# A change to a kernel

A Trainium2 kernel in Tile. Each change is traced through the code before it is run; then its result is given, and at the end why.

## The inputs

From the reference program:

~~~python
D_MODEL = 1024
BATCH = 1
SEQ = 512
DEPTH = 1
PLE_DIM = 256
MIX_WIDTH = D_MODEL
ATTN_WIDTH = MIX_WIDTH // 2
CONV_WIDTH = MIX_WIDTH - ATTN_WIDTH
V_DIM = 64
NOPE_DIM = 64
ROPE_DIM = 32
N_ATTN_HEADS = ATTN_WIDTH // V_DIM
Q_RANK = D_MODEL // 4
KV_RANK = D_MODEL // 4
N_CONV_GROUPS = 8
CONV_K = 3
IN_COLS = Q_RANK + KV_RANK + ROPE_DIM + 3 * CONV_WIDTH
D_FF = ((8 * D_MODEL // 3 + 255) // 256) * 256
ROPE_THETA = 10000.0
Q_BLOCK = 128
EPS = 1e-6
DEPTH_2 = 2
CHUNK = 64
N_MIXERS = 2
RET_HEADS = 4
RET_DK = D_MODEL // RET_HEADS
RET_DV = 2 * RET_DK
RET_QK = RET_HEADS * RET_DK
RET_VW = RET_HEADS * RET_DV
ROPE_BASE = 10000.0
ATT_HEADS = 16
ATT_DH = D_MODEL // ATT_HEADS
PAST_CHUNKS = 8
BAND_PAST = PAST_CHUNKS * CHUNK
BAND = (PAST_CHUNKS + 1) * CHUNK
MAX_REL = 256
REL_TABLE = MAX_REL + CHUNK
D_FF_2 = 4 * D_MODEL
_drawn_inputs = setup_inputs
def setup_inputs(seed=0):
    out = dict(first_inputs(seed))
    for name, value in second_inputs(seed + 1).items():
        if name != "x":
            out[name + "_2"] = value
    return out
def setup_inputs(seed=0):
    import zlib
    import numpy as np
    out = dict(_drawn_inputs(seed))
    spreads = {}
    factors = {'ple_norm': 3.065,
     'mix_norm_g_2': 4.024,
     'ret_gn_g_2': 8.0,
     'att_rel_bias_2': 8.0,
     'mlp_norm_g_2': 3.259}
    for name, (base, spread) in spreads.items():
        noise = np.random.default_rng([zlib.crc32(name.encode()), seed]).standard_normal(out[name].shape)
        drawn = base * np.exp(spread * noise) if base else spread * noise
        out[name] = __import__('jax').numpy.asarray(drawn.astype(out[name].dtype))
    for name, factor in factors.items():
        out[name] = (out[name] * factor).astype(out[name].dtype)
    return out
~~~

## The kernel

This version passes the check below. Parts that the changes do not touch are left out, as marked.

~~~python
from contextlib import ExitStack
import concourse.bass as bass
import concourse.tile as tile
from concourse import mybir
from concourse._compat import with_exitstack
F32 = mybir.dt.float32
F32R = mybir.dt.float32r
I32 = mybir.dt.int32
AF = mybir.ActivationFunctionType
ALU = mybir.AluOpType
AX = mybir.AxisListType
P = 128
T = 512
NT = T // P
D = 1024
KT = D // P
EPS = 1e-6
HW = 80
N_E = (19, 11)
W_OUT = (8, 2, 2, 13, 13)
DOWN = (12, 1, 3, 10, 12)
HC = 100
HE = 60
HT = 30
PER = (14, 10, 6)
OUT = (6, 6)
LAT = (6, 6, 12, 6, 5, 8, 2)
HID = (0, 9)
N_RET = (8, 5)
N_MLP = ((9, 8), (14, 6))
N_CH = (14, 12)
GG = (6, 7, 6)
FIN = (5, 8)
CO = (4, 11)
IDLE = 8
PER2 = (10,) * 8 + (13, 10, 9) + (10,) * 5 + (3,)
BIG = 1.0e30
MAGIC = 12582912.0
INV2PI = (0.15911865234375, 3.628432750701904e-05, 6.4192136051133275e-09, 1.4246381851990009e-12)
GAINS = [
    ("mix_pre", 8), ("q_norm", 2), ("kv_norm", 2), ("conv_w", 12), ("attn_gn", 4), ("conv_gn", 4),
    ("mix_post", 8), ("ffn_pre", 8), ("ffn_post", 8), ("ple", 8), ("mix0", 8), ("mix1", 8),
    ("ret_gn", 16), ("mlp0", 8), ("mlp1", 8), ("final", 8),
]
GOFF = {}
_n = 0
for _name, _cnt in GAINS:
    GOFF[_name] = _n
    _n += _cnt
NGAIN = _n
@with_exitstack
def kernel_body(
    ctx: ExitStack,
    tc: tile.TileContext,
    xT, pT, pos, gains, ident_c, trig_c, causal_c, rope_c, decay_c, strips,
    w_lat, w_in, w_uqk, w_uv, w_oa, w_oc, w_gu, w_gate, w_up, w_down, w_ple_proj, w_pg, w_ple_gate,
    r_qkg, r_v, r_out, a_qk, a_v, a_out, m_w1, m_w2,
    outT,
):
    nc = tc.nc
    act, dve, pe, sp = nc.scalar, nc.vector, nc.tensor, nc.sync
    const = ctx.enter_context(tc.tile_pool(name="const", bufs=1))
    wpool = ctx.enter_context(tc.tile_pool(name="wpool", bufs=3))
    ppool = ctx.enter_context(tc.tile_pool(name="ppool", bufs=22))
    tpool = ctx.enter_context(tc.tile_pool(name="tpool", bufs=8))
    spool = ctx.enter_context(tc.tile_pool(name="spool", bufs=2))
    dpool = ctx.enter_context(tc.tile_pool(name="dpool", bufs=1, space=bass.MemoryType.DRAM))
    psum = ctx.enter_context(tc.tile_pool(name="psum", bufs=8, space=bass.MemoryType.PSUM))
    ctx.enter_context(tc.manual_schedule(engines={mybir.EngineType.PE}))
    def pair():
        return ppool.tile([P, 2, T], F32R, tag="p", name="pair")
    def tmp(dt=F32):
        return tpool.tile([P, T], dt, tag="t", name="tmp")
    def bank(n=T):
        return psum.tile([P, n], F32, tag="b", name="bank")
    def small(n=NT, dt=F32, tag="sm"):
        return spool.tile([P, n], dt, tag=tag, name="small", bufs=12 if tag == "sm" else 4)
    def f32(ap):
        return ap.bitcast(F32)
    def g_(name, i):
        c = GOFF[name] + i
        return gn[:, c:c + 1]
    def mul(out, a, b):
        dve.tensor_tensor(out=out, in0=a, in1=b, op=ALU.mult)
    def add(out, a, b):
        dve.tensor_tensor(out=out, in0=a, in1=b, op=ALU.add)
    def sub(out, a, b):
        dve.tensor_tensor(out=out, in0=a, in1=b, op=ALU.subtract)
    def copy(out, a):
        act.activation(out, a, AF.Copy)
    def split(dst, src, rows=slice(0, P)):
        copy(dst[rows, 0, :], src[rows, :])
        sub(dst[rows, 1, :], src[rows, :], f32(dst[rows, 0, :]))
    def split_gain(src, gain, dst=None, tok=slice(0, T)):
        dst = pair() if dst is None else dst
        act.activation(dst[:, 0, tok], src[:, tok], AF.Copy, scale=gain)
        dve.scalar_tensor_tensor(out=dst[:, 1, tok], in0=src[:, tok], scalar=gain, in1=f32(dst[:, 0, tok]),
                                 op0=ALU.mult, op1=ALU.subtract)
        return dst
    def apply_norm(dst, src, gain, r):
        dve.scalar_tensor_tensor(out=dst, in0=src, scalar=gain, in1=r, op0=ALU.mult, op1=ALU.mult)
    def weight_tiles(pool=None):
        raw = wpool.tile([P, 8 * P], F32, tag="wr", name="wr")
        return [raw] + [(pool or wpool).tile([P, 8 * P], F32R, tag=t, name=t) for t in ("wh", "wl")]
    def load_weights(t, src, c):
        raw, hi, lo = t
        sp.dma_start(raw[:, c], src[:, c])
        with tc.high_priority(offset=HW):
            copy(hi[:, c], raw[:, c])
            sub(lo[:, c], raw[:, c], f32(hi[:, c]))
    def weights(src, n=8 * P):
        t = weight_tiles()
        load_weights(t, src, slice(0, n))
        return t[1:]
    def rows(src, mt, k0=0, nk=8):
        return src[mt * P:(mt + 1) * P, k0 * P:(k0 + nk) * P]
    def mm3(out, ah, al, bh, bl, start, stop):
        pe.matmul(out, lhsT=ah, rhs=bh, start=start, stop=False)
        pe.matmul(out, lhsT=al, rhs=bh, start=False, stop=False)
        pe.matmul(out, lhsT=ah, rhs=bl, start=False, stop=stop)
    ALL = slice(0, T)
    HALVES = (slice(0, T // 2), slice(T // 2, T))
    def units(out, w, cols, acts, start=True, stop=True, tok=ALL):
        hi, lo = w
        n = len(acts)
        for i, (c, a) in enumerate(zip(cols, acts)):
            mm3(out[:, tok], hi[:, c:c + P], lo[:, c:c + P], a[:, 0, tok], a[:, 1, tok],
                start and i == 0, stop and i == n - 1)
            if i < n - 1:
                yield
# ... lines 131 to 150 left out
            w = loaded[kk]
            for k in range(2):
                a = acts[2 * kk + k]
                for m in range(4):
                    c = slice(k * T + m * P, k * T + (m + 1) * P)
                    mm3(outs[m][:, tok], w[0][:, c], w[1][:, c], a[:, 0, tok], a[:, 1, tok],
                        kk + k == 0, kk == KT // 2 - 1 and k == 1)
                    yield
    def units_tok(outs, src, r0, acts):
        nk = len(acts)
        for kk in range(nk // 2):
            w = weights(src[(r0 + kk) * P:(r0 + kk + 1) * P, :])
            for t in range(NT):
                ts = slice(t * P, (t + 1) * P)
                for k in range(2):
                    a = acts[2 * kk + k]
                    c = slice(k * T, (k + 1) * T)
                    mm3(outs[t], a[:, 0, ts], a[:, 1, ts], w[0][:, c], w[1][:, c],
                        kk + k == 0, 2 * kk + k == nk - 1)
                    if 2 * kk + k < nk - 1 or t < NT - 1:
                        yield
    def pull(gen, n):
        for _ in range(n):
            next(gen, None)
    def drain(gen):
        for _ in gen:
            pass
    K8 = [k * P for k in range(KT)]
    class Norm:
        def __init__(self, n, t0=0, nt=NT, acc=None):
            self.n, self.nt = n, nt
            self.tok = slice(t0 * P, (t0 + nt) * P)
            self.acc, self.r, self.col = acc, None, None
            self.eps = acc is not None
            self.waiting = []
        def square(self, src):
            w = self.nt * P
            if self.acc is None:
                self.acc = tmp()[:, :w]
                act.activation(self.acc, src, AF.Square)
            else:
                t = tmp()[:, :w]
                act.activation(t, src, AF.Square)
                if self.eps:
                    add(self.acc, self.acc, t)
                else:
                    dve.scalar_tensor_tensor(out=self.acc, in0=self.acc, scalar=self.n * EPS / P, in1=t,
                                             op0=ALU.add, op1=ALU.add)
                    self.eps = True
        def column(self):
            ps = bank()
            for t in range(self.nt):
                ts = slice(t * P, (t + 1) * P)
                pe.transpose(ps[:, ts], self.acc[:, ts], ident)
            with tc.high_priority(offset=HC):
                self.root(ps)
        def root(self, ps):
            s, u, y, z, w = (small(dt=d, tag=g)[:, :self.nt] for d, g in
                             ((F32, "sm"), (F32, "sm"), (I32, "smi"), (F32, "sm"), (F32, "sm")))
            stt, n = dve.scalar_tensor_tensor, self.n
# ... lines 211 to 220 left out
            stt(out=w, in0=u, scalar=5.0, in1=z, op0=ALU.add, op1=ALU.mult)
            self.col = w
        def spread(self, sbuf=True):
            ps = bank()[:, :self.nt * P]
            for t in range(self.nt):
                pe.transpose(ps[:, t * P:(t + 1) * P], self.col[:, t:t + 1].to_broadcast([P, P]), ident)
            self.r = ps
            if sbuf:
                self.r = spool.tile([P, T], F32, tag="rb", name="rb", bufs=3)
                with tc.high_priority(offset=HC):
                    copy(self.r, ps)
            for f in self.waiting:
                f()
        def then(self, f):
            if self.r is None:
                self.waiting.append(f)
            else:
                f()
        def run(self, gen, a=10, b=8):
            pull(gen, a)
            self.column()
            pull(gen, b)
            self.spread()
    class SplitNorm:
        def __init__(self, n):
            self.whole = Norm(n)
        def square(self, src):
            self.whole.square(src)
        def fold(self):
            acc = self.whole.acc
            self.halves = [Norm(self.whole.n, t, 2, acc[:, t * P:(t + 2) * P]) for t in (0, 2)]
    class Head:
        def __init__(self, qp, kp, rws, strip, scale, vps, c, done, on_act=False, stacked=0):
            self.on_act, self.stacked = on_act, stacked
            self.qp, self.kp, self.rws, self.strip, self.scale = qp, kp, rws, strip, scale
            self.vps, self.c, self.done = vps, c, done
            self.mx, self.sm, self.rs = small(), small(), small()
            self.s = {}
            self.pt = None
        def scores(self, i):
# ... lines 261 to 271 left out
            dve.tensor_tensor_reduce(out=s[:, :n], in0=ps[:, :n], in1=self.strip[:, T - n:T], scale=-self.scale,
                                     scalar=3.0e38, op0=ALU.add, op1=ALU.min, accum_out=self.mx[:, col])
            act.activation(s[:, :n], s[:, :n], AF.Exp, bias=self.mx[:, col], scale=-1.0,
                           accum_out=self.sm[:, col])
            dve.reciprocal(self.rs[:, col], self.sm[:, col])
            if self.on_act:
                act.activation(s[:, :n], s[:, :n], AF.Copy, scale=self.rs[:, col])
            else:
                dve.tensor_scalar(s[:, :n], s[:, :n], self.rs[:, col], None, ALU.mult)
        def turn(self, i, ptp):
            if self.pt is None:
                self.pt = [ptp.tile([P, 13 * P], F32R, tag=f"pt{e}", name="pt") for e in range(2)]
# ... lines 284 to 293 left out
        def pv(self):
            po = bank()
            for j in range(NT):
                v = self.vps[j][:, self.c:self.c + P]
                ks = slice(4 * j * P, (3 * j + NT) * P)
                both = (po[:, j * P:], v, self.pt[0][:, ks])
                one = (po[:64, j * P:], v[:, :64], self.pt[1][:, ks])
                for o, a, b in (both, one) if j < NT - 1 else (one, both):
                    pe.matmul(o, lhsT=a, rhs=b, start=j == 0 and a is v, stop=j == NT - 1 and a is v)
            self.done(po)
    def join(dst, po):
        t = tmp()
        copy(t[:64, :], po[64:, :])
        add(dst, po[:64, :], t[:64, :])
    def value_tile(pool, ps, col=None):
        if pool is None:
            v = pair().rearrange("p e t -> p (e t)")
        else:
            v = pool.tile([P, 2 * T], F32R, tag="v", name="v", bufs=4)
        v4 = v.rearrange("p (h e d) -> p h e d", e=2, d=64)
        s3 = ps.rearrange("p (h d) -> p h d", d=64)
        if col is None:
            copy(v4[:, :, 0, :], s3)
            sub(v4[:, :, 1, :], s3, f32(v4[:, :, 0, :]))
        else:
            act.activation(v4[:, :, 0, :], s3, AF.Copy, scale=col)
            dve.scalar_tensor_tensor(out=v4[:, :, 1, :], in0=s3, scalar=col, in1=f32(v4[:, :, 0, :]),
                                     op0=ALU.mult, op1=ALU.subtract)
        return v
    def attention(n, head, fill, per, ptp, last, ahead=lambda h: None):
        prev = None
        for h in range(n + 1):
# ... lines 326 to 333 left out
                prev.pv()
            if cur:
                pull(fill, 1)
                cur.scores(1)
                cur.scores(0)
                if h + 1 < n:
                    ahead(h + 1)
                pull(fill, per(h) - 5)
                cur.turn(3, ptp)
                pull(fill, 1)
                cur.turn(2, ptp)
                pull(fill, 1)
                cur.turn(1, ptp)
                cur.turn(0, ptp)
            prev = cur
    gn = const.tile([P, NGAIN], F32, name="gn", tag="gn")
    xs = []
    for kt in range(KT):
        t = const.tile([P, T], F32, name=f"x{kt}", tag=f"x{kt}")
        xs.append(t)
    act.dma_start(gn, gains)
    act.dma_start(xs[0], xT[:P, :])
    warm = small(1)
    dve.memset(warm, 0.0)
    copy(warm, warm)
    idle = wpool.tile([P, 8 * P], F32R, tag="wl", name="idle")
    dve.memset(f32(idle[:, :T]), 0.0)
    zero = bank()
    for _ in range(IDLE):
        pe.matmul(zero, lhsT=idle[:, :P], rhs=idle[:, :T], start=True, stop=True)
    ident = const.tile([P, P], F32, name="ident", tag="ident")
    pp, es, n_e, es_t = [], [], Norm(D), []
    def embed_load():
        for k in range(2):
            pr = pair()
            raw = tmp()
            act.dma_start(raw, pT[k * P:(k + 1) * P, :])
            split(pr, raw)
            pp.append(pr)
    def embed(n):
        for mt in range(len(es), len(es) + n):
            if mt % 2 == 0:
                w = weights(w_ple_proj[(mt // 4) * P:(mt // 4 + 1) * P, mt % 4 * 2 * P:(mt % 4 + 2) * 2 * P], 4 * P)
            ps = bank()
            yield from units(ps, w, K8[:2] if mt % 2 == 0 else K8[2:4], pp)
            y = f32(es_t[mt // 2][:, mt % 2, :])
            with tc.high_priority(offset=HE):
                copy(y, ps)
            es.append(y)
            if mt >= 6:
                n_e.square(y)
            yield
    ys, ys_t, mixed = [], [], []
    n_post = SplitNorm(D)
    with tc.tile_pool(name="m1", bufs=1) as m1, tc.tile_pool(name="pt1", bufs=1) as ptp:
        tcst = m1.tile([P, 1], F32, name="tcst", tag="tcst")
        posi = m1.tile([P, 64], I32, name="posi", tag="posi")
        causal = m1.tile([P, T], F32, name="causal", tag="causal")
        n_x = Norm(D)
        hn = []
        def first_in(kt):
            if kt > 0:
                sp.dma_start(xs[kt], xT[kt * P:(kt + 1) * P, :])
            if kt == 3:
                sp.dma_start(tcst, trig_c)
                sp.dma_start(posi, pos)
                sp.dma_start(ident, ident_c)
            if kt == KT - 1:
                sp.dma_start(causal, causal_c)
            return split_gain(xs[kt], g_("mix_pre", kt))
        lat_ps = [bank() for _ in range(4)]
        drain(units4(lat_ps, w_lat, hn, first_in))
        for kt in range(KT):
            n_x.square(xs[kt])
        trig = m1.tile([P, T], F32, name="trig", tag="trig")
        def angles():
            posf, ang, k_, fr, acc, al = (m1.tile([P, 64], F32, name=f"a{i}", tag=f"a{i}") for i in range(6))
            ah = m1.tile([P, 64], F32R, name="ah", tag="ah")
            sc = m1.tile([P, 3, 64], F32, name="sc", tag="sc")
# ... lines 413 to 426 left out
            for i, off in enumerate((0.25, 0.5, 0.0)):
# ... lines 428 to 430 left out
                sub(sc[:, i, :], fr, k_)
            act.activation(sc, sc, AF.Sin, scale=6.2831850)
            hbm = dpool.tile([8, 16, 3, 64], F32, name="hbm", tag="hbm")
            nc.gpsimd.dma_start(hbm.rearrange("b f i n -> (b f) i n"), sc)
# ... lines 435 to 439 left out
        keys = [[pair(), pair()] for _ in range(2)]
        krs, conv, late, vps = [], [], [], []
        n_conv = Norm(512)
        def rotated_keys(i):
            for e, rw in enumerate((slice(64, 128), slice(0, 64))):
                split(keys[i][e], krs[0], rw)
        def first_fill():
            w = weights(rows(w_in, 0))
            ps = bank()
            yield from units(ps, w, K8, hn)
            def key_rope(ps=ps):
                z, z2 = tmp(), tmp()
                kr = m1.tile([P, T], F32, name="kr", tag="kr")
                mul(z, ps, n_x.r)
                mul(z, z, trig)
                copy(z2[0:32, :], z[32:64, :])
                add(kr[0:32, :], z[0:32, :], z2[0:32, :])
                for r0 in (32, 64, 96):
                    copy(kr[r0:r0 + 32, :], kr[0:32, :])
                krs.append(kr)
                rotated_keys(0)
            late.append(key_rope)
            yield
            for c in range(4):
                zz = []
                for part in (1, 2, 0):
                    w = weights(rows(w_in, 1 + 4 * part + c))
                    ps = bank()
                    yield from units(ps, w, K8, hn)
                    def gate(ps=ps, part=part, c=c, zz=zz):
                        if part == 1:
                            zz.append(tmp())
                            copy(zz[0], ps)
                        elif part == 2:
                            u = zz[0]
                            mul(u, ps, u)
                            mul(u, u, r_sq)
                            y = m1.tile([P, T], F32, name=f"conv{c}", tag=f"conv{c}")
                            conv.append(y)
                            dve.tensor_scalar(y, u, g_("conv_w", c), None, ALU.mult)
                            for k in (1, 2):
                                dve.scalar_tensor_tensor(out=y[:, k:], in0=u[:, :T - k],
                                                         scalar=g_("conv_w", 4 * k + c), in1=y[:, k:],
                                                         op0=ALU.mult, op1=ALU.add)
                        else:
                            y = conv[c]
                            mul(y, ps, y)
                            mul(y, y, n_x.r)
                            n_conv.square(y)
                    if vps:
                        gate()
                    else:
                        late.append(gate)
                    yield
        fill = first_fill()
        lat = {}
        n_lat = [Norm(256), Norm(256)]
        zs = []
        def latents():
            for m in range(4):
                z = tmp()
                mul(z, lat_ps[m], n_x.r)
                n_lat[m // 2].square(z)
                zs.append(z)
        n_x.then(latents)
        n_x.run(fill, *LAT[:2])
        pull(fill, LAT[2])
        n_lat[0].column()
        n_lat[1].column()
        pull(fill, LAT[3])
        for i in (1, 0):
            n_lat[i].spread()
            nm = ("q_norm", "kv_norm")[i]
            lat[nm] = []
            for j in range(2):
                t = tmp()
                apply_norm(t, zs[2 * i + j], g_(nm, j), n_lat[i].r)
                pr = pair()
                split(pr, t)
                lat[nm].append(pr)
        r_sq = m1.tile([P, T], F32, name="r_sq", tag="r_sq")
# ... lines 521 to 523 left out
        att = [m1.tile([P, T], F32, name=f"att{i}", tag=f"att{i}") for i in range(4)]
# ... lines 525 to 527 left out
        def project(h):
            if h == 2:
                rotated_keys(1)
            if h % 2 == 0:
                wq[0] = weights(w_uqk[(h // 2) * P:(h // 2 + 1) * P, :], 6 * P)
                ps = bank()
                yield from units(ps, wq[0], K8[:2], lat["kv_norm"])
                for e in range(2):
                    rw = slice(64 * e, 64 * e + 64)
                    k = keys[h // 2 % 2][e]
                    copy(k[rw, 0, :], ps[rw, :])
                    sub(k[rw, 1, :], ps[rw, :], f32(k[rw, 0, :]))
                yield
            ps = bank()
            yield from units(ps, wq[0], K8[2:4] if h % 2 == 0 else K8[4:6], lat["q_norm"])
            raw = tmp()
            nope, turned = (slice(0, 64), slice(64, 128))[::1 if h % 2 == 0 else -1]
            copy(raw[nope, :], ps[nope, :])
            mul(raw[turned, :], ps[turned, :], trig[turned, :])
            qs[h] = pair()
            split(qs[h], raw)
            yield
        def conv_out():
            for mt in range(KT):
                if mt % 2 == 0:
                    w = weights(rows(w_oc, mt // 2))
                    ys_t.append(pair())
                ps = bank()
                yield from units(ps, w, K8[mt % 2 * 4:mt % 2 * 4 + 4], mixed)
                ys.append(f32(ys_t[-1][:, mt % 2, :]))
                n_conv.then(lambda y=ys[-1], ps=ps: mul(y, ps, n_conv.r))
                yield
        def mixer_fill():
            for h in range(1, 7):
                yield from project(h)
                if h == 6:
                    embed_load()
                for _ in range(left * h // 6 - left * (h - 1) // 6):
                    next(fill, None)
                    yield
            yield from fill
            es_t.append(pair())
            for c in range(4):
                mixed.append(split_gain(conv[c], g_("conv_gn", c)))
            yield from project(7)
            yield from embed(2)
            co = conv_out()
            for _ in range(CO[0]):
                next(co)
                yield
            n_conv.column()
            for _ in range(CO[1]):
                next(co)
                yield
            n_conv.spread()
            yield from co
        def mla_head(h):
            def done(po):
                join(att[h // 2][64 * (h % 2):64 * (h % 2) + 64, :], po)
                if h % 2:
                    n_att.square(att[h // 2])
            return Head(qs.pop(h), keys[h // 2 % 2][h % 2], slice(0, P), causal, 96 ** -0.5, vps, h * P, done, True)
        first = project(0)
        pull(first, 2)
        banks = [bank() for _ in range(NT)]
        values = units_tok(banks, w_uv, 0, lat["kv_norm"])
        pull(values, LAT[6])
        drain(first)
        drain(values)
        vps += [value_tile(None, ps) for ps in banks]
        for f in late:
            f()
        pull(fill, LAT[5])
        left = 13 * KT - sum(LAT[:6])
        mf = mixer_fill()
        per = [left * (h + 1) // 6 - left * h // 6 + 2 + h % 2 * 2 for h in range(6)]
        attention(8, mla_head, mf, lambda h: per[h] if h < 6 else PER[h - 6], ptp, PER[2])
        pull(mf, OUT[0])
        n_att.column()
        drain(mf)
        heads = []
        for i in range(4):
            heads.append(split_gain(att[i], g_("attn_gn", i)))
        def out_unit(mt, ps, w, tok):
            yield from units(ps, w, K8[mt % 2 * 4:mt % 2 * 4 + 4], heads, tok=tok)
            def evacuate():
                y, t = ys[mt][:, tok], tmp()[:, tok]
                mul(t, ps[:, tok], n_att.r[:, tok])
                add(y, y, t)
                (n_post if tok == ALL else n_post.halves[HALVES.index(tok)]).square(y)
            n_att.then(evacuate)
            yield
        def att_out():
            for mt in range(5):
                if mt % 2 == 0:
                    w = weights(rows(w_oa, mt // 2))
                yield from out_unit(mt, bank(), w, ALL)
            ws = [w] + [weights(rows(w_oa, 3))] * 2
            ps3 = [bank() for _ in ws]
            n_post.fold()
            for tok in HALVES:
                for k in range(3):
                    yield from out_unit(5 + k, ps3[k], ws[k], tok)
        out = att_out()
        pull(out, OUT[1])
        n_att.spread()
        pull(out, 32 + W_OUT[0] - OUT[1])
        n_post.halves[0].column()
        drain(out)
    ff = tc.tile_pool(name="ff", bufs=3, reuse_waits="tile")
    ffp = ff.__enter__()
    def post_norm_add(norm, ys, gname, nxt):
        tok = norm.tok
        for mt in range(KT):
            t = tmp()
            apply_norm(t[:, tok], ys[mt][:, tok], g_(gname, mt), norm.r)
            add(xs[mt][:, tok], xs[mt][:, tok], t[:, tok])
            nxt(mt, tok)
    def boundary(norm, ys, gname, nxt, fill, counts, src, acts, loaded):
# ... lines 647 to 657 left out
        post_norm_add(b, ys, gname, nxt)
        drain(first)
        drain(fill)
        return banks, units4(banks, src, acts, loaded=loaded, tok=b.tok)
    es_t += [pair(), pair()]
    hn = [pair() for _ in range(KT)]
    def ffn_in(mt, tok):
        split_gain(xs[mt], g_("ffn_pre", mt), hn[mt], tok)
    w4 = load4(w_gu, 1, pool=ffp)
    banks, rest = boundary(n_post, ys, "mix_post", ffn_in, embed(4), W_OUT, w_gu, hn, w4)
    n_x = Norm(D)
    for mt in range(KT):
        n_x.square(xs[mt])
    drain(rest)
    accs = []
    n_post = SplitNorm(D)
    for y in es:
        n_e.square(y)
    def hidden(hid, pg, pu):
        tg, tu = tmp(), tmp()
        mul(tg, pg, n_x.r)
        act.activation(tg, tg, AF.Silu)
        mul(tu, pu, n_x.r)
        mul(tu, tu, tg)
        pr = pair()
        split(pr, tu)
        hid.append(pr)
    def hidden_group(hid, tiles):
        for i in tiles:
            ps = []
            for src in (w_gate, w_up):
                w = weights(rows(src, i))
                ps.append(bank())
                yield from units(ps[-1], w, K8, hn)
                if src is w_up:
                    n_x.then(lambda ps=ps: hidden(hid, *ps))
                yield
    h0 = 0
    for nh in (8, 8, 6):
        hid = []
        if h0 == 0:
            for i in range(2):
                n_x.then(lambda i=i: hidden(hid, banks[i], banks[2 + i]))
            gen = hidden_group(hid, range(2, nh))
            n_x.run(gen, *HID)
            drain(gen)
        else:
            drain(hidden_group(hid, range(h0, h0 + nh)))
        last = h0 + nh == 22
        for mt in range(KT - 3 if last else KT):
            w = weights(rows(w_down, mt, h0, nh), nh * P)
            ps = bank()
            drain(units(ps, w, K8[:nh], hid))
            if h0 == 0:
                y = ffp.tile([P, T], F32, name=f"f{mt}", tag=f"f{mt}", bufs=1)
# ... lines 713 to 718 left out
        if last:
            ws = [weights(rows(w_down, mt, h0, nh), nh * P) for mt in range(KT - 3, KT)]
            ps3 = [bank() for _ in ws]
            n_post.fold()
            def down_last(norm):
                tok = norm.tok
                for mt in range(KT - 3, KT):
                    w, ps = ws[mt - KT + 3], ps3[mt - KT + 3]
                    yield from units(ps, w, K8[:nh], hid, tok=tok)
                    add(accs[mt][:, tok], accs[mt][:, tok], ps[:, tok])
                    norm.square(accs[mt][:, tok])
                    yield
            drain(down_last(n_post.halves[0]))
            second = down_last(n_post.halves[1])
            pull(second, DOWN[0])
            n_post.halves[0].column()
            drain(second)
        h0 += nh
    es_t.append(pair())
    hx = [pair() for _ in range(KT)]
    def ple_in(mt, tok):
        copy(hx[mt][:, 0, tok], xs[mt][:, tok])
        sub(hx[mt][:, 1, tok], xs[mt][:, tok], f32(hx[mt][:, 0, tok]))
    w4 = load4(w_pg, 1, pool=ffp)
    banks, rest = boundary(n_post, accs, "ffn_post", ple_in, embed(2), DOWN, w_pg, hx, w4)
    def embed_add(ps, mt):
        t = tmp()
        act.activation(t, ps, AF.Sigmoid)
        mul(t, t, es[mt])
        add(xs[mt], xs[mt], t)
    class Next:
        def __init__(self, gname):
            self.gname, self.norm, self.hn = gname, Norm(D), [None] * KT
        def take(self, mt):
            self.hn[mt] = split_gain(xs[mt], g_(self.gname, mt))
            self.norm.square(xs[mt])
    nx = Next("mix0")
    n_e.run(rest, *N_E)
    for mt in range(KT):
        apply_norm(es[mt], es[mt], g_("ple", mt), n_e.r)
    drain(rest)
    for mt in range(KT):
        if mt >= 4:
            w = weights(rows(w_ple_gate, mt - 4))
            banks.append(bank())
            drain(units(banks[mt], w, K8, hx))
        embed_add(banks[mt], mt)
        if mt > 0:
            nx.take(mt - 1)
    nx.take(KT - 1)
    ff.__exit__(None, None, None)
    def mlp(i, now, nxt):
        norm, hn = now.norm, now.hn
        def square_relu(hid, ps):
            t = tmp()
            mul(t, ps, norm.r)
            dve.scalar_tensor_tensor(out=t, in0=t, scalar=0.0, in1=t, op0=ALU.max, op1=ALU.mult)
            pr = pair()
            split(pr, t)
            hid.append(pr)
        def group(hid, grp):
            if grp == 0:
                two = [(bank(), weights(rows(m_w1, i * 32 + j))) for j in range(2)]
                parts = [units(ps, w, K8, hn) for ps, w in two]
                for _ in range(2 * KT - 2):
                    next(parts[_ % 2])
                    yield
                for (ps, _), part in zip(two, parts):
                    drain(part)
                    norm.then(lambda ps=ps: square_relu(hid, ps))
                    yield
            for j in range(2 if grp == 0 else 0, 8):
                w = weights(rows(m_w1, i * 32 + grp * 8 + j))
                ps = bank()
                yield from units(ps, w, K8, hn)
                norm.then(lambda ps=ps: square_relu(hid, ps))
                yield
        for grp in range(4):
            hid = []
            gen = group(hid, grp)
            if grp == 0:
                norm.run(gen, *N_MLP[i])
            drain(gen)
            ends = grp == 3 and nxt is None
            for mt in range(KT - 3 if ends else KT):
                w = weights(rows(m_w2, i * KT + mt, grp * 8))
                ps = bank()
                drain(units(ps, w, K8, hid))
                add(xs[mt], xs[mt], ps)
                if ends:
                    final.square(xs[mt])
                elif grp == 3:
                    nxt.take(mt)
            if ends:
                finish(hid, [weights(rows(m_w2, i * KT + mt, grp * 8)) for mt in range(KT - 3, KT)])
    final = SplitNorm(D)
    def finish(hid, ws):
        ps3 = [bank() for _ in ws]
        def product(norm):
            tok = norm.tok
            for w, ps, x in zip(ws, ps3, xs[KT - 3:]):
                yield from units(ps, w, K8, hid, tok=tok)
                add(x[:, tok], x[:, tok], ps[:, tok])
                norm.square(x[:, tok])
                yield
        def output(norm, out):
# ... lines 825 to 830 left out
            for mt in range(KT):
                o = out[mt // 2][:, mt % 2, tok]
                if norm is a:
                    apply_norm(o, xs[mt][:, tok], g_("final", mt), norm.r)
                elif mt in (5, 7):
                    nc.gpsimd.tensor_tensor(out=o, in0=o, in1=r, op=ALU.mult)
                else:
                    mul(o, o, rows_)
                if mt % 2:
                    dst = outT[(mt - 1) * P:(mt + 1) * P, tok].rearrange("(e p) t -> p e t", e=2)
                    (sp, act)[mt // 2 % 2].dma_start(dst, out[mt // 2][:, :, tok])
        final.fold()
        a, b = final.halves
        drain(product(a))
        second = product(b)
        pull(second, FIN[0])
# ... lines 847 to 849 left out
        output(a, out)
        drain(second)
        b.column()
        for mt in range(KT):
            act.activation(out[mt // 2][:, mt % 2, b.tok], xs[mt][:, b.tok], AF.Copy, scale=g_("final", mt))
        output(b, out)
    with tc.tile_pool(name="m2", bufs=1, reuse_waits="tile") as m2:
        cs = []
        for i in range(2):
            t = m2.tile([P, T], F32, name=f"rc{i}", tag=f"rc{i}")
            act.dma_start(t, rope_c[i * P:(i + 1) * P, :])
            cs.append(t)
        norm, hn = nx.norm, nx.hn
        norm.then(lambda: [mul(t, t, norm.r) for t in cs])
        qks, decs = {}, {}
        def query_key(h):
            decs[h] = m2.tile([P, T], F32, name="dec", tag="dec", bufs=2)
            act.dma_start(decs[h], decay_c[h * P:(h + 1) * P, :])
            qks[h] = []
            for base in (0, 8):
                ps = []
                def turn(ps=ps):
                    t1, t2, t3 = tmp(), tmp(), tmp()
                    mul(t1, ps[0], cs[0])
                    mul(t2, ps[1], cs[1])
                    sub(t1, t1, t2)
                    mul(t2, ps[0], cs[1])
                    mul(t3, ps[1], cs[0])
                    add(t2, t2, t3)
                    for t in (t1, t2):
                        pr = pair()
                        split(pr, t)
                        qks[h].append(pr)
                for e in range(2):
                    w = weights(rows(r_qkg, base + 2 * h + e))
                    ps.append(bank())
                    yield from units(ps[e], w, K8, hn)
                    if e:
                        norm.then(turn)
                    yield
        def values(h):
            banks = [bank() for _ in range(NT)]
            drain(units_tok(banks, r_v, 4 * h, hn))
            vps = []
            for t in range(NT):
                v, s = tmp(), small(1, tag="s1")
                act.activation(v, banks[t], AF.Copy, scale=norm.col[:, t:t + 1], accum_out=s)
                dve.tensor_scalar(s, s, -1.0 / T, None, ALU.mult)
                pr = m2.tile([P, 2, T], F32R, tag="rv", name="rv", bufs=8)
                act.activation(pr[:, 0, :], v, AF.Identity, bias=s)
                dve.scalar_tensor_tensor(out=pr[:, 1, :], in0=v, scalar=s, in1=f32(pr[:, 0, :]),
                                         op0=ALU.add, op1=ALU.subtract)
                vps.append(pr)
            return vps
        def retain(h):
            qk = qks.pop(h)
            pts = []
            for j in range(NT):
# ... lines 908 to 916 left out
                pr = m2.tile([P, 2, T], F32R, tag="rv", name="rv", bufs=8)
# ... lines 918 to 937 left out
        def gates(h, gnorm, os_, ys):
            for e in range(4):
                w = weights(rows(r_qkg, 16 + 4 * h + e))
                ps = bank()
                yield from units(ps, w, K8, hn)
                t = tmp()
                mul(t, ps, norm.r)
                act.activation(t, t, AF.Silu)
                def finish(t=t, e=e):
                    mul(t, t, gnorm.r)
                    dve.scalar_tensor_tensor(out=t, in0=os_[e], scalar=g_("ret_gn", 4 * h + e), in1=t,
                                             op0=ALU.mult, op1=ALU.mult)
                    pr = pair()
                    split(pr, t)
                    ys.append(pr)
                gnorm.then(finish)
                yield
        nx = Next("mlp0")
        gen = query_key(0)
        norm.run(gen, *N_RET)
        drain(gen)
        for h in range(4):
            if h % 2 == 0:
# ... lines 961 to 974 left out
            if h % 2:
                for mt in range(KT):
                    w = weights(rows(r_out, mt, 4 * (h - 1)))
                    ps = bank()
                    drain(units(ps, w, K8, ys))
                    add(xs[mt], xs[mt], ps)
                    if h == 3:
                        nx.take(mt)
    now, nx = nx, Next("mix1")
    mlp(0, now, nx)
    with tc.tile_pool(name="m3", bufs=2, reuse_waits="tile") as m3, tc.tile_pool(name="pt3", bufs=1) as ptp:
        norm, hn = nx.norm, nx.hn
        outs, vv, qks = {}, {}, {}
        kls = []
        for i in range(3):
            kl = m3.tile([P, 2, T], F32R, name=f"kl{i}", tag=f"kl{i}", bufs=1)
# ... lines 991 to 993 left out
        def values8(c):
            banks = [bank() for _ in range(NT)]
            yield from units_tok(banks, a_v, 4 * c, hn)
            norm.then(lambda: vv.update({c: [value_tile(m3, banks[t], norm.col[:, t:t + 1])
                                             for t in range(NT)]}))
            yield
        def project2(hp):
            qk = []
            for base, sc in ((0, 0.125), (8, 1.0)):
                w = weights(rows(a_qk, base + hp))
                ps = bank()
                yield from units(ps, w, K8, hn)
                t = tmp()
                dve.scalar_tensor_tensor(out=t, in0=ps, scalar=sc, in1=norm.r, op0=ALU.mult, op1=ALU.mult)
                pr = pair()
                for e in range(2):
                    here, there = (slice(0, 64), slice(64, 128))[::1 if e == 0 else -1]
                    copy(pr[here, e, :], t[here, :])
                    if base == 0:
                        sub(pr[there, e, :], t[here, :], f32(pr[here, e, :]))
                    else:
                        copy(pr[there, e, :], t[here, :])
                qk.append(pr)
                if base == 0:
                    yield
            kl = kls[hp % 3]
            for e in range(2):
                rw = slice(64 * e, 64 * e + 64)
                sub(kl[rw, e, :], t[rw, :], f32(pr[rw, e, :]))
            qks[hp] = qk[0], (qk[1], kl)
            yield
        nx = Next("mlp1")
        def output(pairs, final):
            for mt in range(KT):
                w = weights(rows(a_out, mt, pairs[0], len(pairs)), len(pairs) * P)
                ps = bank()
                yield from units(ps, w, K8, [outs[p] for p in pairs])
                add(xs[mt], xs[mt], ps)
                if final:
                    nx.take(mt)
                yield
        def chunk_fill():
            for hp in (2, 3, 4):
                yield from project2(hp)
            yield from values8(1)
            for hp in (5, 6, 7):
                yield from project2(hp)
            yield from output(range(5), False)
        otmp, bias = {}, {}
        def load_strip(h):
            bias[h] = m3.tile([P, T], F32, name="strip", tag="strip", bufs=1)
            act.dma_start(bias[h], strips[h * P:(h + 1) * P, :])
        def chunk_head(h):
            hp, e = h // 2, h % 2
            strip = bias.pop(h)
            rw = slice(64 * e, 64 * e + 64)
            def done(po):
                if e == 0:
                    otmp[hp] = tmp()
                join(otmp[hp][rw, :], po)
                if e == 1:
                    outs[hp] = pair()
                    split(outs[hp], otmp.pop(hp))
            return Head(*qks[hp], rw, strip, 1.0, vv[h // 8], (h % 8) * P, done, False, e + 1)
        gen = values8(0)
        norm.run(gen, *N_CH)
        drain(gen)
        for hp in range(2):
            drain(project2(hp))
        cf = chunk_fill()
        load_strip(0)
        attention(16, chunk_head, cf, lambda h: PER2[h], ptp, PER2[16], load_strip)
        drain(cf)
        drain(output(range(5, 8), True))
    mlp(1, nx, None)
_INS = ["xT", "pT", "pos", "gains", "ident_c", "trig_c", "causal_c", "rope_c", "decay_c", "strips",
        "w_lat", "w_in", "w_uqk", "w_uv", "w_oa", "w_oc", "w_gu", "w_gate", "w_up", "w_down", "w_ple_proj",
        "w_pg", "w_ple_gate",
        "r_qkg", "r_v", "r_out", "a_qk", "a_v", "a_out", "m_w1", "m_w2"]
def _constants():
    import numpy as np
    f32 = np.float32
    half = 16
    inv = (1.0 / np.power(f32(10000.0), np.arange(half, dtype=f32) / f32(half))).astype(f32)
    trig = np.tile(inv, 8).reshape(128, 1)
    p = np.arange(128)[:, None]
    u = np.arange(512)[None, :]
    causal = np.where(u - 384 > p, f32(-BIG), f32(0.0)).astype(f32)
# ... lines 1082 to 1092 left out
def _layout(i):
    import numpy as np
    def tiles(w):
        k, m = w.shape
        return w.reshape(k // 128, 128, m // 128, 128).transpose(2, 1, 0, 3).reshape(m, k)
    def vtiles(w):
        k, m = w.shape
        return w.reshape(k // 256, 2, 128, m // 512, 512).transpose(3, 0, 2, 1, 4).reshape(-1, 1024)
    def halves(w):
        return w.reshape(4, 128, 4, 2, 128).transpose(2, 1, 3, 0, 4).reshape(-1, 1024)
    def pieces(w):
        m = w.shape[1]
        return w.reshape(2, 128, m // 512, 4, 128).transpose(2, 1, 3, 0, 4).reshape(-1, 1024)
    a = {}
    a["xT"] = i["x"][0].T
    a["pT"] = i["p"][0, 0].T
    a["pos"] = np.repeat(i["positions"].reshape(8, 1, 64), 16, 1).reshape(128, 64)
# ... lines 1110 to 1146 left out
    a["r_qkg"] = tiles(np.concatenate([w[:, :2048], w[:, 4096:]], 1))
# ... lines 1148 to 1156 left out
def kernel(**inputs):
# ... lines 1158 to 1165 left out
    for name in _INS:
        a = _np.ascontiguousarray(laid[name])
        arrays[f"in_{name}_dram"] = a
        args.append(nc.dram_tensor(f"in_{name}_dram", a.shape, _mybir.dt.from_np(a.dtype), kind="ExternalInput").ap())
    args.append(nc.dram_tensor("out_0_dram", (1024, 512), F32, kind="ExternalOutput").ap())
# ... lines 1171 to 1176 left out
~~~

## The check

Each version is built for the chip and then run in the instruction-level simulator with its race detector on. The run must end, and the outputs must be finite and agree with the reference within bounds. A version can fail by a data race, a semaphore race, a deadlock, NaN or inf, wrong values, a read of memory that it has not written, or a refusal by the build. The simulator fills memory that was never written with NaN and refuses most reads of bytes that still belong to an earlier tile. Tile gives a tile its slot at its first write; tiles of one tag take their slots in the order in which the code first writes them, while other ready work may be reordered; a deadlock over slots is found when the kernel is built.

## Change 1, to the kernel above

~~~diff
--- before.py
+++ after.py
@@ -26,7 +26,7 @@
 OUT = (6, 6)
 LAT = (6, 6, 12, 6, 5, 8, 2)
 HID = (0, 9)
-N_RET = (8, 5)
+N_RET = (14, 6)
 N_MLP = ((9, 8), (14, 6))
 N_CH = (14, 12)
 GG = (6, 7, 6)
@@ -77,6 +77,8 @@
         return spool.tile([P, n], dt, tag=tag, name="small", bufs=12 if tag == "sm" else 4)
     def f32(ap):
         return ap.bitcast(F32)
+    def preload(func, ap):
+        act.activation(small(1, tag="s1"), ap, func)
     def g_(name, i):
         c = GOFF[name] + i
         return gn[:, c:c + 1]
@@ -169,6 +171,14 @@
                         kk + k == 0, 2 * kk + k == nk - 1)
                     if 2 * kk + k < nk - 1 or t < NT - 1:
                         yield
+    def together(parts, ends):
+        for i in range(2 * KT - 2):
+            next(parts[i % 2])
+            yield
+        for part, end in zip(parts, ends):
+            drain(part)
+            end()
+            yield
     def pull(gen, n):
         for _ in range(n):
             next(gen, None)
@@ -352,7 +362,7 @@
         t = const.tile([P, T], F32, name=f"x{kt}", tag=f"x{kt}")
         xs.append(t)
     act.dma_start(gn, gains)
-    act.dma_start(xs[0], xT[:P, :])
+    sp.dma_start(xs[0], xT[:P, :])
     warm = small(1)
     dve.memset(warm, 0.0)
     copy(warm, warm)
@@ -486,6 +496,7 @@
                             mul(y, ps, y)
                             mul(y, y, n_x.r)
                             n_conv.square(y)
+                            mixed.append(split_gain(y, g_("conv_gn", c)))
                     if vps:
                         gate()
                     else:
@@ -567,8 +578,6 @@
                     yield
             yield from fill
             es_t.append(pair())
-            for c in range(4):
-                mixed.append(split_gain(conv[c], g_("conv_gn", c)))
             yield from project(7)
             yield from embed(2)
             co = conv_out()
@@ -595,6 +604,7 @@
         drain(first)
         drain(values)
         vps += [value_tile(None, ps) for ps in banks]
+        preload(AF.Exp, n_lat[1].col[:, :1])
         for f in late:
             f()
         pull(fill, LAT[5])
@@ -779,14 +789,8 @@
         def group(hid, grp):
             if grp == 0:
                 two = [(bank(), weights(rows(m_w1, i * 32 + j))) for j in range(2)]
-                parts = [units(ps, w, K8, hn) for ps, w in two]
-                for _ in range(2 * KT - 2):
-                    next(parts[_ % 2])
-                    yield
-                for (ps, _), part in zip(two, parts):
-                    drain(part)
-                    norm.then(lambda ps=ps: square_relu(hid, ps))
-                    yield
+                yield from together([units(ps, w, K8, hn) for ps, w in two],
+                                    [lambda ps=ps: norm.then(lambda: square_relu(hid, ps)) for ps, _ in two])
             for j in range(2 if grp == 0 else 0, 8):
                 w = weights(rows(m_w1, i * 32 + grp * 8 + j))
                 ps = bank()
@@ -880,6 +884,12 @@
                         pr = pair()
                         split(pr, t)
                         qks[h].append(pr)
+                if h + base == 0:
+                    ws = [weights(rows(r_qkg, e)) for e in range(2)]
+                    ps += [bank(), bank()]
+                    yield from together([units(p, w, K8, hn) for p, w in zip(ps, ws)],
+                                        [lambda: None, lambda turn=turn: norm.then(turn)])
+                    continue
                 for e in range(2):
                     w = weights(rows(r_qkg, base + 2 * h + e))
                     ps.append(bank())
@@ -1057,6 +1067,7 @@
             return Head(*qks[hp], rw, strip, 1.0, vv[h // 8], (h % 8) * P, done, False, e + 1)
         gen = values8(0)
         norm.run(gen, *N_CH)
+        preload(AF.Exp, norm.col[:, :1])
         drain(gen)
         for hp in range(2):
             drain(project2(hp))
~~~

### Trace

1. The diff, hunk by hunk.
 - `N_RET` becomes `(14, 6)`: pull counts around the norm of the retention block.
 - New `preload(func, ap)`: an ACT activation into a `small(1, tag="s1")` tile of `spool`, 4 slots.
 - New generator `together(parts, ends)`: alternates two `units` generators, touches no buffer itself.
 - `xs[0]` is loaded by `sp` instead of `act`.
 - In `gate`, part 0: `mixed.append(split_gain(y, g_("conv_gn", c)))` is added, one `ppool` tile of tag "p" per `c`.
 - In `mixer_fill`: the loop that built the four `mixed` pairs after `yield from fill` is removed.
 - `preload(AF.Exp, n_lat[1].col[:, :1])` before the `late` loop.
 - `group` in `mlp` uses `together`.
 - `query_key`: for `h + base == 0` two weights and two banks are interleaved by `together`, then `continue`.
 - `preload(AF.Exp, norm.col[:, :1])` after `norm.run(gen, *N_CH)`.

2. `xs[0]` on the sync queue. `xs[0]` is a `const` tile written only by this DMA before `first_in(0)` reads it, and `first_in` skips the load for `kt == 0`. Tile places the semaphore whichever engine issues. Closed.

3. First `preload`. Is `n_lat[1].col` written? `n_lat[1].column()` runs `root`, which ends in `self.col = w`, well before. Each `root` takes four "sm" tiles, so the two latent norms take eight of twelve, and the heads that take more "sm" tiles are created later. The output is `[P, 1]` in SBUF and is read by nobody; the "s1" tag has four slots. The operands are ordinary ACT operands. Closed.

4. Move of the `mixed` pairs: data first. `gate` for part 0 runs `mul(y, ps, y)`, `mul(y, y, n_x.r)`, `n_conv.square(y)`, then the split, so `y` is final when read. `conv_out` reads `mixed` after `yield from fill`, when all four entries exist in order c = 0..3. The values are the same as before. The open question is slots: does the earlier allocation fit `ppool` with `bufs=22`?

5. Holders of tag "p" in the first mixer, from the printed lines.
 - `hn`: eight pairs, by `split_gain` in `first_in`. Each unit of `first_fill` does `units(ps, w, K8, hn)`, so all eight live until the last matmul of unit 12.
 - `lat`: four pairs, `q_norm` read until `project(7)`, `kv_norm` until `project(6)`.
 - `vps`: four, because `value_tile(None, ps)` takes `pair()`; read until the last head's `pv`.
 - `keys`: four. Two are written by `rotated_keys(0)` in `key_rope`, two by `rotated_keys(1)` at `project(2)`; `keys[0]` is used again by heads 4 and 5, `keys[1]` by 6 and 7.
 - `qs[h]`: one per head, from `project(h)` until that head's score matmuls.
 
 The fixed holders from `project(2)` on are 8 + 4 + 4 + 4 = 20, leaving two slots, one for the current and one for the next `qs`. That fits 22 exactly in the code before the change.

6. Does the passing code already exceed 22 through `embed_load`? Its two pairs come after `qs[6]`, in head 5, making 24 wanted. They are not needed by any matmul before `embed(2)`; `qs[5]` is released by head 5's scores and `hn` by the remaining fill matmuls, none of which reads `pp`. So the wait there ends. That count does not contradict the constant.

7. When is each `mixed` pair now first written? One fill unit takes 8 pulls: seven yields from `units`, one after the gate. `left = 13 * KT - sum(LAT[:6])` = 104 - 43 = 61, so 43 pulls precede attention. (The pull of `LAT[4]` is not in the printed lines; `left` accounts for it.) Gates with part 0 end units 3, 6, 9 and 12, at pulls 32, 56, 80 and 104.
 - `mixed[0]`: pull 32 of the 35 taken before `vps` is filled, so its gate sits in `late` and runs before attention.
 - The segment after `project(h)` takes `left * h // 6 - left * (h - 1) // 6` pulls: 10 for h = 1 (pulls 44 to 53), 10 for h = 2 (54 to 63), 10 for h = 3 (64 to 73).
 - `mixed[1]`: pull 56, the third after `project(2)`, before `project(3)`.
 - `mixed[2]`: pull 80, after `project(4)`; `mixed[3]`: pull 104, the last after `project(6)`.

8. Slots by hand. Before attention: `hn` 8, `lat` 4, `vps` 4, `qs[0]`, `keys[0]` 2, `mixed[0]`: 20. `qs[1]` makes 21. When head 0's scores release `qs[0]`, 20 remain. `project(2)` in head 1 writes `keys[1]`: 22. `qs[2]` waits until head 1's scores release `qs[1]`; nothing those scores read is waiting, so it gets that slot. Resident: 20 fixed, `mixed[0]`, `qs[2]`: 22.

9. Next in first-write order is `mixed[1]`, then `qs[3]`. `mixed[1]` waits for head 2's scores to release `qs[2]`, then takes that slot. Resident: `hn` 8, `lat` 4, `vps` 4, `keys` 4, `mixed[0]`, `mixed[1]`: 22, with no `qs` at all. `qs[3]` needs a 23rd.

10. Can any of the 22 be released before head 3's scores?
 - `hn`: needs fill pulls up to 104. Those after pull 73 are issued after `project(4)`, which follows in head 3; PE is under `tc.manual_schedule(engines={mybir.EngineType.PE})`, so its order is the code's. Head 3's score matmuls stand in front of the later part of the fill and read `qs[3]`.
 - `lat` needs `project(7)`, `vps` needs `pv` of head 7, `keys[0]` needs heads 4 and 5, `keys[1]` is read by head 3 itself.
 - `mixed[0]` and `mixed[1]` are read only by `conv_out`, after the whole fill.
 
 Left-out lines of `attention` and `scores` decide only where within a head the pulls fall. Head 3's scores cannot come after pull 104, because `per` gives head 3 only about 14 pulls.
 So `qs[3]` waits for a release that stands behind PE work that waits for `qs[3]`. This is a closed cycle over slots. Freedom on ACT or DVE does not help, since tiles of one tag keep their first-write order and no released slot exists.

11. `together` in `mlp`: 14 alternate steps give each generator seven, then each `drain` issues the eighth matmul group; `ends` binds `ps=ps`. Same order as the removed loop. Closed.

12. `query_key(0)`: two `weights` calls hold two of three `wpool` slots, two banks are taken, and `turn` sees `ps` through its default, filled by `ps +=`. Sixteen yields come as before. `N_RET` sums to 20, inside the 32 yields of `gen`. No fault there.

13. Second `preload`: `norm.run` has called `column`, so `norm.col` exists, and `value_tile` reads it too. Closed.

14. Weighing: the only fault found is in the moved `mixed` pairs. The cycle at `qs[3]` holds on every schedule, because PE order is fixed and the 22 slots are all held. It concerns slot allocation, so it is expected at the build, before any value is computed. Forecast: a deadlock.

Verdict before the run: it deadlocks (chance of passing: 4 in 100).

### Result

The version deadlocked.

~~~text
DeadlockException: Deadlock detected!
Tile pair_1073 (needed by I-1074, InstActivation from kernel.py::92) is waiting for a slot of tag 'p' of pool 'ppool' (bufs=22); all of that tag's slots are held by pair_122, pair_132, pair_166, pair_176, pair_210, pair_217, pair_251, pair_259, pair_372, pair_373, pair_374, pair_375, pair_585, pair_590, pair_602, pair_607, pair_716, pair_719, pair_722, pair_725, pair_742, pair_996.
Tile wh_1428 (needed by I-1431, InstActivation from kernel.py::92) is waiting for a slot of tag 'wh' (without tag= or offset=, a tile's tag is its name) of pool 'wpool' (bufs=3); all of that tag's slots are held by wh_1175, wh_1206, wh_1304.
Tile wr_1692 (needed by I-1695, InstDMACopy from kernel.py::109) is waiting for a slot of tag 'wr' (without tag= or offset=, a tile's tag is its name) of pool 'wpool' (bufs=3); all of that tag's slots are held by wr_1427, wr_1485, wr_1579.
If the tiles on a line above must be live at the same time, raise bufs= for their tag or give some of them another tag.
  line 1182, in kernel: with _tile.TileContext(nc) as tc:
~~~

## Trying a fix

Step 10 found it: pair_1073 is qs[3], held off by hn (pair_122 to pair_259), keys (pair_372 to pair_375), lat (pair_585 to pair_607), vps (pair_716 to pair_725), and mixed[0] and mixed[1] (pair_742, pair_996). The append in gate set it off.

~~~diff
--- before.py
+++ after.py
@@ -497,5 +497,4 @@
                             mul(y, y, n_x.r)
                             n_conv.square(y)
-                            mixed.append(split_gain(y, g_("conv_gn", c)))
                     if vps:
                         gate()
@@ -579,4 +578,6 @@
             yield from fill
             es_t.append(pair())
+            for c in range(4):
+                mixed.append(split_gain(conv[c], g_("conv_gn", c)))
             yield from project(7)
             yield from embed(2)
~~~

The four mixed pairs are again first written after the whole fill, when hn can release its eight slots, so 20 fixed holders leave two for the query pairs and the order in ppool is that of the passing kernel. The remaining risk is a fault hidden behind this one: the two weights and banks of query_key(0) with N_RET at (14, 6), or a preload. Three wpool slots and eight banks should suffice for them. Chance of passing: 93 in 100.

The patched version passed the check.

The pass confirms that the early `mixed` pairs caused the slot cycle and that nothing hidden behind it fails; it does not test each remaining hunk alone, and the patched version was not run on a chip. The patch cures the fault for the check and gives up only the early building of those pairs. More `bufs`, or another tag for them, could serve only if SBUF has room.

## Why change 1 failed

The rule comes from the kernel's `bufs=22` and from Tile's slot order: tiles of one tag are first written in code order, and a slot is freed only after its tile's last use, read or write. Before the change the `mixed` pairs came after `yield from fill`, when every matmul on `hn` had been issued, so two slots stayed free for the current and the next `qs[h]`.

On a chip. The build stops while the instructions are being ordered, so no program exists and nothing reaches a chip.

The trace in hindsight. The forecast of the trace was right, by the right cause. Steps 8 to 10 decided it, and their counts of pulls and slots hold on recounting.

One detail in step 10 is false: "`lat` needs `project(7)`". Only the two `q_norm` pairs do; the two `kv_norm` pairs are last read in `project(6)`, as step 5 says. Both come after head 3's scores, so the cycle stands. Step 6 makes the same slip: `project(6)` reads the `kv_norm` pairs for the last time before it writes `qs[6]`, so `embed_load` does not bring the count to 24; its conclusion, that the passing code fits, stands.

Step 7 rested on left-out lines for `LAT[4]`, and step 10 for where pulls fall inside a head. The holder list, with the first `mixed` pair numbered soon after the four `vps` pairs, supports the first; the absence of any `qs` pair from the list, together with the deadlock, supports the second. The pass of the patched version supports the closures of steps 2, 3, 11, 12 and 13, whose lines it keeps.

To carry over. When a change moves a pool tile's first write earlier, count that tag's live tiles at that write and at every later first write up to the moved tile's last reader. Then check whether the next release stands, in a fixed engine order, behind an instruction that waits for a slot.
